# A change to a kernel

A Trainium2 kernel in Tile. Each change is traced through the code before it is run; then its result is given, and at the end why.

## The inputs

From the reference program:

~~~python
D_MODEL = 1024
BATCH = 1
SEQ = 512
DEPTH = 1
HEAD_DIM = 64
NSA_HEADS = D_MODEL // (2 * HEAD_DIM)
NSA_KV_GROUPS = max(1, NSA_HEADS // 4)
NSA_HPG = NSA_HEADS // NSA_KV_GROUPS
NSA_CMP_LEN = 32
NSA_CMP_STRIDE = 16
NSA_CMP_HID = 128
NSA_SEL_BLOCK = 64
NSA_SEL_TOP = 16
NSA_WINDOW = 512
NSA_Q_CHUNK = 64
MOBA_HEADS = D_MODEL // (2 * HEAD_DIM)
MOBA_BLOCK = 256
MOBA_TOP = 3
MOBA_Q_CHUNK = 32
N_EXPERTS = 32
TOP_K = 4
D_FF = 1024
SWIGLU_LIMIT = 7.0
SWIGLU_ALPHA = 1.702
MOE_BLOCK = 128
EPS = 1e-6
NEG = -1e30
FORCE_SCORE = 1e4
NSA_W = NSA_HEADS * HEAD_DIM
NSA_KV_W = NSA_KV_GROUPS * HEAD_DIM
MOBA_W = MOBA_HEADS * HEAD_DIM
MIX_W = NSA_W + MOBA_W
IN_WIDTHS = (NSA_W, NSA_KV_W, NSA_KV_W, NSA_KV_W, NSA_KV_W, NSA_KV_W, NSA_KV_W,
             3 * NSA_HEADS, MOBA_W, MOBA_W, MOBA_W)
IN_W = sum(IN_WIDTHS)
_gather_blocks = jax.vmap(jax.vmap(lambda blocks, idx: blocks[idx]))
CONV_C = 1024
CONV_W = 31
FOX_HEADS = 16
FOX_HD = 64
Q_BLOCK = 128
def setup_inputs(seed=0):
    out = dict(first_inputs(seed))
    for name, value in second_inputs(seed + 1).items():
        if name != "x":
            out[name + "_2"] = value
    return out
def setup_inputs(seed=0):
    import zlib
    import numpy as np
    out = dict(_drawn_inputs(seed))
    spreads = {}
    factors = {'ln1_g': 7.255,
     'ln2_g': 2.974,
     'nsa_q_gain': 8.0,
     'nsa_k_gain': 8.0,
     'moba_q_gain': 8.0,
     'moba_k_gain': 8.0,
     'router_b': 3.07,
     'exp_b1': 7.301,
     'exp_b2': 34.404,
     'norm1_g_2': 3.031,
     'conv_ln_g_2': 19.917,
     'conv_ln_b_2': 21.136,
     'normf_g_2': 8.233,
     'conv_b_2': 8.0,
     'norm2_g_2': 7.295}
    for name, (base, spread) in spreads.items():
        noise = np.random.default_rng([zlib.crc32(name.encode()), seed]).standard_normal(out[name].shape)
        drawn = base * np.exp(spread * noise) if base else spread * noise
        out[name] = jnp.asarray(drawn.astype(out[name].dtype))
    for name, factor in factors.items():
        out[name] = (out[name] * factor).astype(out[name].dtype)
    return out
~~~

## The kernel

This version passes the check below. Parts that the changes do not touch are left out, as marked.

~~~python
import itertools
import math
from contextlib import ExitStack
import numpy as np
import concourse.bacc as bacc
import concourse.bass as bass
import concourse.tile as tile
from concourse import mybir
from concourse.bass_utils import run_bass_kernel_spmd
F = mybir.dt.float32
FR = mybir.dt.float32r
BF = mybir.dt.bfloat16
# ... lines 13 to 15 left out
OP = mybir.AluOpType
AX = mybir.AxisListType
PSUM = bass.MemoryType.PSUM
NEG = -1e30
S, D = 512, 1024
TB, KC = 4, 8
# ... lines 22 to 33 left out
class Model:
    def __init__(self, tc, A, out):
        self.tc, self.nc, self.A, self.out = tc, tc.nc, A, out
# ... lines 37 to 39 left out
    def pool(self, name, bufs=1, side=None, space=None):
        kw = {}
        if side:
            kw["side"] = side
        if space is not None:
            kw["space"] = space
        p = self.tc.alloc_tile_pool(name=name, bufs=bufs, **kw)
        self.open.append(p)
        return p
    def close(self, *pools):
        for p in pools:
            p.release()
            self.open.remove(p)
# ... lines 53 to 56 left out
    def setup(self):
        nc, A = self.nc, self.A
        self.cst = c = self.pool("cst")
        self.per = self.pool("per")
        tc = self.tc
        self.x1_d = tc.dram_tile([S, D], F, name="x1_d")
        self.x_d = tc.dram_tile([S + CAP, D], F, name="x_d")
# ... lines 64 to 66 left out
        for tb in range(TB):
# ... lines 68 to 89 left out
    def x_tiles(self):
        self.xp = [self.per.tile([128, 2 * D], F, name="xt", bufs=2).rearrange("p (t d) -> p t d", t=2)
                   for _ in range(2)]
        self.xt = [self.xp[tb // 2][:, tb % 2] for tb in range(TB)]
# ... lines 94 to 96 left out
    def col(self, name, n=8):
        o = COLS[name]
        return self.colv[:, o:o + n]
    def split(self, hi, lo, src, hi_eng="a"):
        nc = self.nc
        if hi_eng == "a":
            nc.scalar.activation(hi, src, AF.Copy)
        else:
            nc.vector.tensor_copy(hi, src)
        nc.vector.tensor_tensor(lo, src, hi.bitcast(F), op=OP.subtract)
# ... lines 107 to 109 left out
        nc.tensor.matmul(ps, lh, rh, start=start, stop=False)
        nc.tensor.matmul(ps, lh, rl, start=False, stop=False)
        nc.tensor.matmul(ps, ll, rh, start=False, stop=stop)
    def transpose_in(self, psp, src, tb, hT, tag="tr", bufs=None):
        nc = self.nc
        for kq in range(2):
            ps = psp.tile([128, 4, 128], F, name="tr", tag=tag, bufs=bufs)
            for k in range(4):
                kk = kq * 4 + k
                nc.tensor.transpose(ps[:, k], src[:, kk * 128:(kk + 1) * 128], self.ident)
            hi, lo = (t[:, kq * 4:kq * 4 + 4, tb * 128:(tb + 1) * 128] for t in hT)
# ... lines 121 to 128 left out
    def rms_rows(self, pool, src, junk, n=TB):
        nc = self.nc
        ss = pool.tile([128, n], F, name="ss", bufs=2)
        for tb in range(n):
# ... lines 133 to 140 left out
        nc.scalar.activation(rs, ss, AF.Ln, bias=self.eps, scale=1.0 / D)
        nc.scalar.activation(rs, rs, AF.Exp, scale=-0.5)
# ... lines 143 to 148 left out
    def stream(self, pool, chunks, bufs=3, ahead=2, three=False):
        nc = self.nc
        raw, spl = {}, {}
        chunks = list(chunks)
# ... lines 153 to 155 left out
                raw[i] = pool.tile([128, KC, n], F, name="sraw", bufs=bufs)[:, :, :chunks[i].shape[2]]
                nc.sync.dma_start(raw[i], chunks[i])
        def split(i):
            if i < len(chunks):
                r = raw.pop(i)
                spl[i] = tuple(pool.tile([128, KC, n], FR, name=f"s{x}", bufs=ahead + 1)[:, :, :r.shape[2]]
                               for x in "hl")
                nc.scalar.activation(spl[i][0], r, AF.Copy)
                (self.low or nc.vector).tensor_tensor(spl[i][1], r, spl[i][0].bitcast(F), op=OP.subtract)
                load(i + bufs)
        for i in range(bufs):
            load(i)
        yield
        for i in range(ahead):
            split(i)
        yield
        if three:
            split(2)
            yield [spl.pop(i) for i in range(3)]
            for i in range(3, 3 + ahead):
                split(i)
            yield
        for i in range(3 if three else 0, len(chunks)):
            split(i + ahead)
            yield spl.pop(i)
    def zT(self, ps, w, hT):
        for k in range(KC):
            self.mm3(ps, [t[:, k] for t in w], [t[k] for t in hT], k == 0, k == KC - 1)
# ... lines 184 to 190 stand in the diff
            for tb in range(TB):
                nc.tensor.transpose(p2[:, tb * 128:tb * 128 + 128], t[:, tb * 128:tb * 128 + 128], self.ident)
            nc.scalar.activation(dst, p2.rearrange("p (t c) -> p t c", t=TB), AF.Copy)
# ... lines 194 to 201 stand in the diff
        def rest():
            p2 = mm()
            nc.tensor.matmul(p2[:, :n], self.blk, sq[:, :n], start=True, stop=True)
            rr = pool.tile([128, 512], F, name="rr", bufs=bufs)
            nc.scalar.activation(rr[:, :n], p2[:, :n], AF.Ln, bias=self.eps, scale=1.0 / 64)
            nc.scalar.activation(rr[:, :n], rr[:, :n], AF.Exp, scale=-0.5)
            t, r = sq[:, :n], rr[:, :n]
            nc.scalar.activation(t, r, AF.Square, scale=0.125)
# ... lines 210 to 215 stand in the diff
        for f in later:
            f()
    def ada_load(self, pool, g, a, bufs):
        t = pool.tile([128, 512], F, name="adaw", bufs=bufs)
        self.nc.sync.dma_start(t, self.A["ada_w"][a * 128:a * 128 + 128, g * 512:(g + 1) * 512])
        return t
    def ada_step(self, acc, src, k):
        nc, sil = self.nc, self.sil[:, k:k + 1]
        if k == 0:
            nc.vector.tensor_scalar(acc, src, sil, None, op0=OP.mult)
        else:
            nc.vector.scalar_tensor_tensor(acc, src, sil, acc, op0=OP.mult, op1=OP.add)
    def ada_sums(self, pool, gs, done, lag=4):
        nc = self.nc
        parts = [(g, a) for g in gs for a in range(KC)]
# ... lines 231 to 234 left out
        def step(i):
# ... lines 236 to 246 left out
            if k == lag - 1 and i > lag:
                done(g - 1, st.pop(g - 1))
        def last():
            done(gs[-1], st.pop(gs[-1]))
        for i in range(2):
            load(i)
        return [lambda i=i: step(i) for i in range(len(parts))] + [lambda: None] * lag + [last]
    def block1(self):
        nc, A = self.nc, self.A
        self.ws = self.pool("ws1")
# ... lines 257 to 272 stand in the diff
        def banks(*names):
            it = itertools.cycle(names)
            def take():
                n = next(it)
                return psa.tile([128, 512], F, name=n, bufs=2 if n == "ot" else 1)
            return take
        mm, tile, small = banks("mm", "ot"), banks("acc", "pt0", "pt1"), banks("sc0", "sc1")
# ... lines 280 to 286 left out
        cT = self.col("c")
# ... lines 288 to 330 left out
        for tb in range(TB):
# ... lines 332 to 339 left out
        for tb in range(TB):
            for kq in range(2):
                ps = tile().rearrange("p (k n) -> p k n", k=4)
                for k in range(4):
                    kk = kq * 4 + k
# ... lines 345 to 380 left out
            for i in range(2):
                part(i, k)
# ... lines 383 to 388 stand in the diff
            ps = tile()
            self.zT(ps, next(w1), hT)
            return ps
        iq = pb.tile([128, TB, 32], I32, name="iq")
        nc.gpsimd.iota(iq, pattern=[[128, TB], [-16, 32]], base=0, channel_multiplier=1)
        dc, ok, neg = (pb.tile([128, TB, 32], F, name=n) for n in ("dc", "ok", "neg"))
# ... lines 395 to 397 left out
        nc.vector.tensor_scalar(dc, dc, 15.5, None, op0=OP.subtract)
        ea = self.pool("ea", side="right")
        cw2 = ea.tile([128, 2, 64], F, name="cw2")
        nc.sync.dma_start(cw2, A["nsa_cmp_w2"].rearrange("v p m -> p v m"))
        hid = ea.tile([128, 2, 2, 32], F, name="hid")
# ... lines 403 to 406 left out
        def compress(v):
            ps = tile_T()
            kvp = ea.tile([128, 16, 2, 32], F, name="kvp", bufs=2)
            for g in range(2):
                nc.vector.tensor_copy(kvp[:, :, g, 31], self.col("pos", 32)[:, v * 16:v * 16 + 16])
                z = ps[64 * g:64 * g + 64].rearrange("p (n l o) -> p o l n", l=8, o=2)
                for o in range(2):
                    for a in range(2):
                        dst, src = kvp[64 * o:64 * o + 64, 8 * a:8 * a + 8, g, :31], z[:, o, :, a:a + 31]
                        if o == g:
                            nc.scalar.activation(dst, src, AF.Copy)
                        else:
                            nc.vector.tensor_copy(dst, src)
            def rest():
                p2 = small()[:, :64].rearrange("p (g n) -> p g n", g=2)
                for l in range(16):
                    nc.tensor.matmul(p2, cw1[v][:, l], kvp[:, l], start=l == 0, stop=l == 15)
                u = ea.tile([128, 2, 32], F, name="gu", bufs=2)
                b = ea.tile([128, 1], F, name="gb", bufs=2)
                nc.vector.tensor_copy(b, p2[:, 0, 31:32])
                nc.scalar.activation(u, p2, AF.Identity, bias=b)
                self.gelu(ea, hid[:, v], u, [128, 2, 32])
            self.later.append(rest)
        def compressed():
# ... lines 431 to 437 stand in the diff
            nc.vector.tensor_copy(vcc, p2)
        def gates(pool):
            ps = tile_T()
            t = pool.tile([32, S], F, name="gT")
            nc.scalar.activation(t, ps[:32], AF.Copy)
            def turn():
                p2 = mm()
                for tb in range(TB):
                    nc.tensor.transpose(p2[:, tb * 32:tb * 32 + 32], t[:, tb * 128:tb * 128 + 128],
                                        self.ident[:32, :32])
                nc.scalar.activation(gat, p2[:, :128].rearrange("p (t c) -> p t c", t=TB)[:, :, :24], AF.Copy)
                self.sigmoid(gat, gat)
            self.later.append(turn)
        compress(0)
# ... lines 452 to 459 stand in the diff
        self.close(ea)
        pm = self.pm = self.pool("pm", side="right")
        self.g2 = pm.tile([128, D], F, name="g2")
        at = self.pool("at1", side="right")
        mm = banks("mm")
        def work():
            take = banks("acc", "ot")
            for i in range(-2, 15):
# ... lines 468 to 471 left out
                for k in range(KC):
                    self.mm3(ps, [t[:, k] for t in w], [t[k] for t in hT], k == 0, k == KC - 1)
                    if k < KC - 1:
                        yield
                if i < 0:
                    self.turned((vs, vw)[i], ps, at, mm)
                    yield
# ... lines 479 to 489 stand in the diff
        bias, pcT, turns = {}, {}, {}
        half = lambda i: slice(64 * i, 64 * i + 64)
# ... lines 492 to 508 stand in the diff
                nc.vector.tensor_tensor(w[:, i], ps, cb, op=OP.add)
            m = at.tile([128, 2, TB, 1], F, name="cm", bufs=2)
            full = [128, 2, TB, 32]
            nc.vector.tensor_reduce(m, w, axis=AX.X, op=OP.max)
            nc.vector.tensor_tensor(w, w, m.to_broadcast(full), op=OP.subtract)
            nc.scalar.activation(w, w, AF.Exp)
            nc.vector.tensor_reduce(m, w, axis=AX.X, op=OP.add)
            nc.vector.reciprocal(m, m)
            for i in range(2):
                nc.vector.tensor_tensor(m[:, i, :, 0], m[:, i, :, 0], gv[:, :, i, j, 0], op=OP.mult)
                nc.vector.tensor_tensor(w[:, i], w[:, i], ok, op=OP.mult)
            nc.vector.tensor_tensor(w, w, m.to_broadcast(full), op=OP.mult)
            w2 = at.tile([128, TB, 2, 32], F, name="cw2")
            nc.vector.tensor_copy(w2, w.rearrange("p i t n -> p t i n"))
            def turn():
                p2 = psa.tile([64, S], F, name="pt0")
                for qb in range(TB):
                    nc.tensor.transpose(p2[:, qb * 128:qb * 128 + 128], w2[:, qb].rearrange("p i n -> p (i n)"),
                                        self.ident)
                pcT[j] = at.tile([64, S], F, name="pcT", bufs=2)
                nc.scalar.activation(pcT[j], p2, AF.Copy)
            turns[j] = turn
# ... lines 531 to 538 stand in the diff
            return f
        units = []
        def add(q, k, v, j, **kw):
            for qb in range(TB):
                qs = slice(qb * 128, qb * 128 + 128)
# ... lines 544 to 550 stand in the diff
                        o=lambda i, key=kw["key"], qs=qs: ots[key][half(i), qs],
                        start=not kw["gated"], stop=br == len(k) - 1))
                    if kw["gated"] and br == 0:
                        def pre(j=j, qs=qs, key=kw["key"]):
                            for i in range(2):
                                r = slice(32 * i, 32 * i + 32)
                                nc.tensor.matmul(ots[key][half(i), qs], vcc[r], pcT[j][r, qs], start=True, stop=False,
                                                 tile_position=(32 * i, 64 * i))
                        units[-1]["pre"] = pre
            first = units[-TB * len(k)]
            first["begin"] = kw["begin"]
            if kw["gated"]:
                units[2 - TB * len(k)]["begin"] = lambda: turns[j]()
            first_pre = first.get("pre")
            def open_o(key=kw["key"], first_pre=first_pre):
                self.flush()
                ots[key] = psa.tile([128, S], F, name="ot", bufs=2)
                if first_pre:
# ... lines 569 to 579 stand in the diff
            abr[g] = at.tile([1, 512], F, name="abr")
            nc.scalar.dma_start(abr[g], A["ada_b"][:, 512 * g:512 * g + 512])
        def done(g, acc):
            if g == 9:
                bias_row(10)
            def f():
                ps = mm()
                if g < 10:
                    column(ps[:, :4], acc, self.one[:, :1])
                    columns(ps[:, :4], g)
                else:
                    cs = slice(512 * g - 5120, 512 * g - 4608)
                    nc.tensor.matmul(ps, self.one, acc, start=True, stop=False)
                    nc.tensor.matmul(ps, self.one[:1], abr[g], start=False, stop=True)
                    nc.scalar.activation(self.g2[:, cs], ps, AF.Copy)
                    if g == 10:
# ... lines 596 to 607 stand in the diff
            del todo[:m]
            if self.later:
                self.later.pop(0)()
# ... lines 611 to 615 left out
        for _ in W:
            pass
        self.flush()
        self.raw, self.xg = {}, {}
# ... lines 620 to 626 stand in the diff
        self.moe_start()
        psm = self.pool("psm1b", space=PSUM)
        mm = lambda: psm.tile([128, 512], F, name="mm", bufs=2)
        pso = self.pool("pso", space=PSUM)
        rw, rwa = (o1.tile([128, KC, 32], F, name=n) for n in ("rw", "rwa"))
        nc.scalar.dma_start(rw, A["router_w"].rearrange("(k p) n -> p k n", p=128))
        self.rb = pm.tile([128, 32], F, name="rb")
        nc.scalar.dma_start(self.rb, bcast_rows(A["router_b"], 32))
# ... lines 635 to 638 left out
        nc.vector.scalar_tensor_tensor(aff[:, 8:], mcol[:, 32:40], 1.0, self.col("ln2_g"), op0=OP.add, op1=OP.mult)
# ... lines 640 to 646 left out
        for j in range(8):
# ... lines 648 to 657 left out
            def turn(j=j, x1=x1, cols=cols):
                pl = pso.tile([128, TB, 32], F, name="pl")
                p2 = pso.tile([128, TB, 128], F, name="yt", bufs=2)
# ... lines 661 to 664 left out
                if j == 0:
                    nc.vector.tensor_copy(self.lg, pl)
                    pb = pso.tile([128, 32], F, name="pb")
# ... lines 668 to 686 left out
    def router(self):
        nc, A, c = self.nc, self.A, self.pm
# ... lines 689 to 721 left out
        for tb in range(TB):
            nc.vector.scalar_tensor_tensor(lg[:, tb], lg[:, tb], rs[:, tb:tb + 1], self.rb, op0=OP.mult, op1=OP.add)
        for tb in range(TB):
            nc.vector.max(mx[:, tb], lg[:, tb])
        for tb in range(TB):
# ... lines 727 to 733 left out
        ot = rt.tile([128, TB, 4, 2, 32], BF, name="ot")
        for tb in range(TB):
# ... lines 736 to 744 left out
        for tb in range(TB):
# ... lines 746 to 748 left out
        for tb in range(TB):
# ... lines 750 to 754 left out
        at = rt.tile([128, TB, 4, 128], BF, name="at")
        big = [128, 4, 128]
        pi = psr.tile([128, 2, 32], F, name="pi")
        for tb in range(TB):
# ... lines 759 to 763 left out
        for tb in range(TB):
# ... lines 765 to 782 left out
    def gates(self, psm, tok, cf, place, mx, oh, at, rank, io):
# ... lines 784 to 812 left out
        for tb in range(TB):
# ... lines 814 to 834 left out
        self.close(rt)
    def attend(self, units, pool, psp, scb=2, awb=2):
        nc = self.nc
        N = len(units)
        st = [None] * N
        def scores(u):
            if "begin" in u:
                u["begin"]()
            n = 128 * (u["qb"] + 1)
            s = dict(n=n, ps=[])
# ... lines 845 to 851 stand in the diff
            return s
        def soft(u, s):
# ... lines 854 to 856 left out
            for i in range(2):
                w = pool.tile([128, 512], F, name=f"aw{i}", bufs=awb)
                m = pool.tile([128, 1], F, name=f"am{i}", bufs=2)
                nc.vector.tensor_tensor_reduce(w[:, :n], s["ps"][i][:, :n], u["bias"](i), -1.0, 3e38,
                                               OP.add, OP.min, m)
                p = pool.tile([128, 512], F, name=f"ap{i}", bufs=3)
                nc.scalar.activation(p[:, :n], w[:, :n], AF.Exp, scale=-1.0, bias=m,
# ... lines 864 to 913 left out
    def moe_start(self):
        nc, A = self.nc, self.A
# ... lines 916 to 925 left out
        tiles = {}
# ... lines 927 to 954 left out
                self.raw[i] = self.per.tile([128, 2 * D], F, name="xt", bufs=2)
# ... lines 956 to 964 left out
    def moe_split(self, i, eng=None):
        nc = self.nc
        if i < 32 * 24:
            t, h = divmod(i, 2)
            src = self.raw[t][:, h * D:h * D + D]
            hi, lo = (self.ms.tile([128, D], FR, name=f"e{n}", bufs=5) for n in ("hi", "lo"))
# ... lines 971 to 977 left out
    def moe(self):
        nc, A = self.nc, self.A
# ... lines 980 to 993 left out
            return tuple(mo.tile([128, KC, 128], FR, name=f"xgT{i}", bufs=2) for i in "hl")
# ... lines 995 to 1015 left out
            sg = mo.tile([128, 512], F, name="sg", bufs=1)
# ... lines 1017 to 1026 left out
            hi, lo = (mo.tile([128, 4, 128], FR, name=f"gT{i}") for i in "hl")
# ... lines 1028 to 1118 left out
                        hi, lo = (mo.tile([128, 512], FR, name=f"gT{i}") for i in "hl") if n else \
                            (self.ms.tile([128, D], FR, name=f"e{i}", bufs=5)[:, :512] for i in ("hi", "lo"))
# ... lines 1121 to 1133 left out
        for tb in range(TB):
# ... lines 1135 to 1144 left out
    def overflow(self):
        nc, A, tc = self.nc, self.A, self.tc
        with tc.If(self.most > CAP):
# ... lines 1148 to 1150 left out
            for tb in range(TB):
# ... lines 1152 to 1154 left out
                for kq in range(2):
                    ps = pso.tile([128, 4, 128], F, name="otr")
                    for k in range(4):
                        kk = kq * 4 + k
# ... lines 1159 to 1168 left out
    def overflow_expert(self, ov, pso, hT, e):
        nc, A = self.nc, self.A
# ... lines 1171 to 1181 left out
        for tb in range(TB):
# ... lines 1183 to 1219 left out
    def norm_T(self, pool, psp, ss, gain, hT, tag="mm", bufs=None, first=None, each=None):
# ... lines 1221 to 1223 left out
        for tb in range(TB):
# ... lines 1225 to 1229 left out
        for k in range(KC):
# ... lines 1231 to 1236 left out
            hi, lo = (t[k] for t in hT)
# ... lines 1238 to 1254 left out
    def block2(self):
        nc, A = self.nc, self.A
        self.ws = self.pool("ws", side="right")
        self.w2 = self.stream(self.ws, (A["w2"][i * 128:(i + 1) * 128].rearrange("p (k n) -> p k n", k=KC)
# ... lines 1259 to 1265 stand in the diff
        nc.vector.memset(one, 1.0 / D)
        cp = b2.tile([96, S], BF, name="cpart")
        R = b2.tile([96, S], BF, name="R")
# ... lines 1269 to 1271 left out
        mm = lambda: psm.tile([128, 512], F, name="mm", bufs=3)
# ... lines 1273 to 1275 left out
        self.norm_T(nt, psn, ss, self.col("n1g"), hT, first=lambda: next(self.w2),
                    each=self.along(mm(), hT, self.w2))
        self.close(psn, nt)
        at = self.pool("at2", side="right")
        psa = self.pool("psa2", space=PSUM)
        fm = self.col("foxmask", 34)
# ... lines 1282 to 1285 left out
        def tile_T(src=hT):
            ps = mm()
            self.zT(ps, next(self.w2), src)
            return ps
        def forget():
# ... lines 1291 to 1296 left out
            nc.scalar.activation(lf[1], lf[1], AF.Ln, bias=1.0)
            nc.vector.scalar_tensor_tensor(lf[0], lf[0], 0.0, lf[1], op0=OP.min, op1=OP.subtract)
            nc.vector.memset(lf[1], 0.0)
            nc.vector.tensor_tensor_scan(lf[2], lf[0], lf[1], 0.0, OP.add, OP.add)
            bt = conv[3].bitcast(BF)[:96, :S]
            c = lf[2][:96]
            nc.vector.tensor_copy(cp, c)
            for i in (1, 2):
                nc.vector.tensor_tensor(c, c, cp if i == 1 else bt, op=OP.subtract)
                nc.vector.tensor_copy(bt, c)
                nc.vector.tensor_copy(cp[32 * i:32 * i + 32], bt[32 * i:32 * i + 32])
            nc.vector.tensor_scalar(R, cp, fm[:96, 0:1], fm[:96, 1:2], op0=OP.mult, op1=OP.add)
        def value(j):
# ... lines 1310 to 1319 stand in the diff
            nc.vector.tensor_scalar(o, z[:, :S], taps[:, 31 * j:31 * j + 1], self.col("conv_b")[:, j:j + 1],
                                    op0=OP.mult, op1=OP.add)
# ... lines 1322 to 1325 left out
            if j == 1:
                todo.append(lambda: nc.gpsimd.tensor_tensor(total, conv[0], o, op=OP.add))
# ... lines 1328 to 1333 left out
        def gate(dst):
            nc.scalar.activation(dst, tile_T(), AF.Tanh, scale=0.5)
        sgb = []
        def work():
# ... lines 1338 to 1346 stand in the diff
                yield
                yield
            for j in range(8):
                gate(v[j])
                yield
            for j in range(8):
                gate(sgb[j])
                yield
        L = [None] * 8
        def make(j):
            L[j] = at.tile([96, 2, S], BF, name="L", bufs=2)
            for i in range(2):
                h = 2 * j + i
                nc.vector.tensor_scalar(L[j][:, i], cp, fm[:96, 2 + 2 * h:3 + 2 * h], fm[:96, 3 + 2 * h:4 + 2 * h],
                                        op0=OP.mult, op1=OP.add)
        def evac(j, ot):
            def f():
                q[j], k[j] = again("q", j), again("k", j)
                nc.scalar.activation(q[j], ot, AF.Copy)
                nc.vector.tensor_tensor(k[j], ot, q[j].bitcast(F), op=OP.subtract)
            return f
        units = []
        half = lambda i: slice(64 * i, 64 * i + 64)
        for j in range(8):
# ... lines 1371 to 1385 stand in the diff
        W = work()
        for _ in range(4):
# ... lines 1388 to 1394 stand in the diff
        self.flush()
        self.low = None
        while todo:
            background(6)
        self.close(psa, at)
# ... lines 1400 to 1404 left out
        cv = list(conv)
        ps = psl.tile([128, S], F, name="lsum", bufs=2)
        next(W)
        nc.tensor.matmul(ps, one, total, start=True, stop=True)
# ... lines 1409 to 1412 left out
        ps = psl.tile([128, S], F, name="lsum", bufs=2)
# ... lines 1414 to 1429 left out
        def norm(j):
            u = cv[j]
            nc.vector.tensor_tensor(u, u, lf[1], op=OP.mult)
            nc.scalar.activation(u, u, AF.Identity, scale=self.col("conv_ln_g")[:, j:j + 1],
                                 bias=self.col("conv_ln_b")[:, j:j + 1])
            sg = silu[j] = pl.tile([128, S], F, name="sg", bufs=6)
            nc.scalar.activation(sg, u, AF.Tanh, scale=0.5)
            nc.vector.scalar_tensor_tensor(sg, sg, 1.0, u, op0=OP.add, op1=OP.mult)
        def split(j):
            sg = silu[j]
            conv[j] = again("conv", j)
            nc.scalar.activation(hT[0][j], sg, AF.Copy, scale=0.5)
            nc.vector.scalar_tensor_tensor(conv[j], sg, 0.5, hT[0][j].bitcast(F), op0=OP.mult, op1=OP.subtract)
        silu = {}
        ahead = 0
        for _ in W:
# ... lines 1446 to 1465 left out
        for j in range(8):
# ... lines 1467 to 1469 left out
            def turn(j=j, t=t):
                p2 = psl.tile([128, TB, 128], F, name="lsum", bufs=2)
# ... lines 1472 to 1498 left out
        self.psa = self.pool("psa6", space=PSUM)
        self.uraw, self.usp, self.act = {}, {}, {}
        self.done = 0
# ... lines 1502 to 1507 left out
    def split_u(self, i, eng):
        if i < 128:
            r = self.uraw.pop(i)
            hi = self.du.tile([128, KC, 128], FR, name="uh", bufs=2)
            lo = self.du.tile([128, KC, 128], FR, name="ul", bufs=2)
# ... lines 1513 to 1522 left out
        hi, lo = self.usp.pop(i)
        ps = self.psa.tile([128, 384], F, name="a", bufs=2)
# ... lines 1525 to 1533 left out
        nc, A = self.nc, self.A
        self.peer_start()
        psp = self.pool("ps4", bufs=2, space=PSUM)
        mm = lambda: psp.tile([128, 512], F, name="mm")
# ... lines 1538 to 1542 left out
                         each=self.along(psp.tile([128, 512], F, name="mm"), hT, self.w2))
# ... lines 1544 to 1552 left out
        keys = {}
        def load_keys(h):
            keys[h] = pq.tile([128, 2, 128], F, name="keys", bufs=2)
# ... lines 1556 to 1608 left out
        def ranks(h, tb=every):
# ... lines 1610 to 1612 left out
        def codes(h, eng, tb=every):
            eq, _, code = (t[:, tb] for t in st[h])
            eng.tensor_tensor(eq, eq, code[:, :, None, :].to_broadcast(eq.shape), op=OP.mult)
        def gather(h, tb=every):
# ... lines 1617 to 1704 left out
        at = self.done
# ... lines 1706 to 1740 left out
    def peer(self):
        nc, A, pp = self.nc, self.A, self.pp
# ... lines 1743 to 1754 left out
        def split(i):
            if i < 128:
                r = raw.pop(i)
                hi = dn.tile([128, D], FR, name="vh", bufs=2)
                lo = dn.tile([128, D], FR, name="vl", bufs=2)
                nc.scalar.activation(hi, r, AF.Copy)
                nc.vector.tensor_tensor(lo, r, hi.bitcast(F), op=OP.subtract)
                spl[i] = hi, lo
                load(i + 2)
# ... lines 1764 to 1791 left out
            ah, al = (dn.tile([128, 384], FR, name=f"a{x}", bufs=2) for x in "hl")
            self.split(ah, al, a)
            return ah, al
        def second(i, a):
            hi, lo = spl.pop(i)
# ... lines 1797 to 1816 left out
        done = 0
        half = [slice(512 * n, 512 * n + 512) for n in range(2)]
        ss4, rs4 = (dn.tile([128, TB], F, name=n) for n in ("ss", "rs"))
        ss, rs = ([t[:, (i + 1) % 4:(i + 1) % 4 + 1] for i in range(TB)] for t in (ss4, rs4))
        def add(tb):
            x = self.xt[tb]
            if tb < 3:
                for n in range(2):
                    nc.vector.tensor_tensor(x[:, half[n]], x[:, half[n]], out[tb][n], op=OP.add)
            else:
                nc.vector.tensor_tensor(x, x, acc, op=OP.add)
            junk = dn.tile([128, D], F, name="vr", bufs=2)
            nc.scalar.activation(junk, x, AF.Square, accum_out=ss[tb])
            y = dn.tile([128, D], F, name="gu", bufs=NG)
            if tb == 2:
                self.rms_end(dn, ss4[:, :2], rs4[:, :2])
                for i in (3, 0):
                    store(i, y4[i])
            (nc.vector if tb == 2 else nc.gpsimd).tensor_tensor(y, x, g, op=OP.mult)
            nc.scalar.activation(rs[tb], ss[tb], AF.Ln, bias=self.eps, scale=1.0 / D)
            nc.scalar.activation(rs[tb], rs[tb], AF.Exp, scale=-0.5)
            return y
# ... lines 1839 to 1867 left out
        for tb in (3, 0, 1, 2):
            y4[tb] = add(tb)
        self.rms_end(dn, ss4[:, 2:], rs4[:, 2:])
        for tb in (1, 2):
            store(tb, y4[tb])
        self.close(psp, dn, self.dx, self.psa, self.du, pp)
    def sigmoid(self, out, z):
        nc = self.nc
        nc.vector.tensor_scalar(out, z, -80.0, None, op0=OP.max)
        nc.scalar.activation(out, out, AF.Exp, scale=-1.0)
        nc.vector.tensor_scalar(out, out, 1.0, None, op0=OP.add)
        nc.vector.reciprocal(out, out)
    def gelu(self, pool, out, u, shape):
# ... lines 1881 to 1883 left out
        nc.vector.tensor_scalar(t, t, 0.044715, 1.0, op0=OP.mult, op1=OP.add)
        nc.vector.tensor_tensor(t, t, u, op=OP.mult)
        nc.vector.tensor_scalar(t, t, 2 * math.sqrt(2 / math.pi), None, op0=OP.mult)
        self.sigmoid(t, t)
        nc.vector.tensor_tensor(out, t, u, op=OP.mult)
COLS = {}
def ktile(a):
    return np.ascontiguousarray(a.reshape(8, 128, -1).transpose(1, 0, 2).reshape(128, -1))
def layout(inp):
    f = lambda n: np.asarray(inp[n])
    col = lambda v: np.ascontiguousarray(v.reshape(-1, 128).T)
    parts, off = [], 0
    def put(name, a):
        nonlocal off
        COLS[name] = off
        parts.append(a)
        off += a.shape[1]
    put("c", col(f("c")[0]))
    put("ln1_g", col(f("ln1_g")[0]))
    put("ada_b", col(f("ada_b")[0, :5120]))
    put("ln2_g", col(f("ln2_g")[0]))
    put("n1g", col(f("norm1_g_2")))
    put("n2g", col(f("norm2_g_2")))
    two = lambda v: np.concatenate([v, v]).reshape(128, 1)
    put("nqg", two(f("nsa_q_gain")[0]))
    put("nkg", two(f("nsa_k_gain")[0]))
    put("mqg", two(f("moba_q_gain")[0]))
    put("mkg", two(f("moba_k_gain")[0]))
# ... lines 1912 to 1914 left out
    for n in ("conv_b", "conv_ln_g", "conv_ln_b"):
        put(n, col(f(n + "_2")))
    put("fox_bf", np.tile(f("fox_bf_2"), 8).reshape(128, 1))
    p = np.arange(128) % 32
    fm = np.zeros((128, 34), np.float32)
# ... lines 1920 to 1923 left out
    out = {"colv": np.ascontiguousarray(np.concatenate(parts, 1))}
    out["x"] = f("x")[0]
    w = f("w_in")[0]
    cut = lambda a, o, j=0: a[:, o + 128 * j:o + 128 * j + 128]
    wq = w[:, :512].reshape(1024, 2, 4, 64).transpose(0, 2, 1, 3).reshape(1024, 512)
    chunks = [cut(w, o) for o in (512, 640, 768, 1024)] + [cut(wq, 0)]
    chunks += [np.tile(w[:, 1280:1304], (1, 6))[:, :128], cut(w, 896), cut(w, 1152)] + [cut(wq, 0, j) for j in (1, 2, 3)]
    for j in range(4):
        chunks += [cut(w, o, j) for o in (1304, 1816, 2328)]
    wo = f("w_out")[0]
    wo = np.concatenate([wo[:512].reshape(2, 4, 64, D).transpose(1, 0, 2, 3).reshape(512, D), wo[512:]], 0)
    chunks += [cut(wo, 0, j) for j in range(8)]
    out["w1"] = np.concatenate([ktile(a) for a in chunks], 0)
    out["router_w"], out["router_b"] = f("router_w")[0], f("router_b")
    w1 = f("exp_w1")[0].reshape(32, 4, 2, 128, 2, 2, 512).transpose(0, 5, 1, 3, 2, 4, 6).reshape(32, 8, 128, 2048)
    w2 = f("exp_w2")[0].reshape(32, 4, 2, 128, 1024).transpose(0, 1, 3, 2, 4).reshape(32, 4, 128, 2048)
    out["exp_w"] = np.concatenate([w1, w2], 1).reshape(32 * 12 * 128, 2048)
    out["exp_b"] = np.concatenate([f("exp_b1")[0], f("exp_b2")[0]], 1)
# ... lines 1942 to 1945 left out
    chunks = [np.tile(w[:, 5120:5136], (1, 8))]
    for j in range(8):
        chunks += [cut(w, o, j) for o in (2048, 3072, 4096, 1024, 0)]
    for a, o, n in ((w, 5136, 8), (w, 6160, 8), (f("w_fox_out_2"), 0, 8), (f("w_conv_out_2"), 0, 8),
                    (f("w_out_2"), 0, 8), (f("peer_wq_2"), 0, 16)):
        chunks += [cut(a, o, j) for j in range(n)]
# ... lines 1952 to 1955 left out
    ks = np.stack([f("peer_k1_2"), f("peer_k2_2")])
# ... lines 1957 to 1981 left out
~~~

## The check

Each version is built for the chip and then run in the instruction-level simulator with its race detector on. The run must end, and the outputs must be finite and agree with the reference within bounds. A version can fail by a data race, a semaphore race, a deadlock, NaN or inf, wrong values, a read of memory that it has not written, or a refusal by the build. The simulator fills memory that was never written with NaN and refuses most reads of bytes that still belong to an earlier tile. Tile gives a tile its slot at its first write; tiles of one tag take their slots in the order in which the code first writes them, while other ready work may be reordered; a deadlock over slots is found when the kernel is built.

## Change 1, to the kernel above

~~~diff
--- before.py
+++ after.py
@@ -184,7 +184,7 @@
         self.flush()
     def turned(self, dst, ps, pool, mm, after=None):
         nc = self.nc
-        t = pool.tile([128, S], F, name="vT", bufs=1)
+        t = pool.tile([128, S], F, name="hn")
         nc.scalar.activation(t, ps, AF.Copy)
         def turn():
             p2 = mm()
@@ -194,8 +194,25 @@
             if after:
                 after()
         self.later.append(turn)
-    def head_norm(self, pool, mm, ps, gain, out, n=512, bufs=1):
+    def split_queries(self, A, src, scale=1.0):
         nc = self.nc
+        for i in range(2):
+            h, o = slice(64 * i, 64 * i + 64), slice(64 - 64 * i, 128 - 64 * i)
+            nc.scalar.activation(A[i][h], src[h], AF.Copy, scale=scale)
+            nc.vector.scalar_tensor_tensor(A[i][o], src[h], scale, A[i][h].bitcast(F), op0=OP.mult, op1=OP.subtract)
+    def split_keys(self, B, L, src):
+        nc = self.nc
+        for i in range(2):
+            h, o = slice(64 * i, 64 * i + 64), slice(64 - 64 * i, 128 - 64 * i)
+            nc.scalar.activation(B[i][h], src[h], AF.Copy)
+            nc.scalar.activation(B[i][o], src[h], AF.Copy)
+            nc.vector.tensor_tensor(L[i][h], src[h], B[i][h].bitcast(F), op=OP.subtract)
+    def zero_other(self, L):
+        for i in range(2):
+            self.nc.vector.memset(L[i][64 - 64 * i:128 - 64 * i].bitcast(F), 0.0)
+    def head_norm(self, pool, mm, ps, gain, done, n=512, bufs=1):
+        nc = self.nc
+        out = pool.tile([128, 512], F, name="hn")[:, :n]
         sq = pool.tile([128, 512], F, name="sq", bufs=2)
         nc.scalar.activation(sq[:, :n], ps, AF.Square)
         nc.scalar.activation(out, ps, AF.Copy, scale=-0.5)
@@ -210,6 +227,7 @@
             nc.vector.scalar_tensor_tensor(t, p2[:, :n], 64e-6, t, op0=OP.add, op1=OP.mult)
             nc.vector.scalar_tensor_tensor(r, t, -3.0, r, op0=OP.add, op1=OP.mult)
             nc.vector.scalar_tensor_tensor(out, out, gain, r, op0=OP.mult, op1=OP.mult)
+            done(out)
         self.later.append(rest)
     def flush(self):
         later, self.later = self.later, []
@@ -257,16 +275,20 @@
         w1 = self.stream(self.ws, (A["w1"][i * 128:(i + 1) * 128].rearrange("p (k n) -> p k n", k=KC)
                                    for i in range(31)), three=True)
         pa = self.pool("p1a")
-        qn, qm, km = ([pa.tile([128, S], F, name=f"{n}{j}") for j in range(4)] for n in ("qn", "qm", "km"))
+        two = lambda p, n: [p.tile([128, S], FR, name=f"{n}{i}") for i in range(2)]
+        qn, qm = ([two(pa, f"{n}{j}_") for j in range(4)] for n in ("qn", "qm"))
         cat = [None] * 8, [None] * 8
         mcol = pa.tile([128, 40], F, name="mcol")
         self.sil = pa.tile([128, 8], F, name="sil")
         qg = pa.tile([128, 2], F, name="qg")
         pb = self.pool("p1b")
-        ks, kw = (pb.tile([128, S], F, name=n) for n in ("ks", "kw"))
         vs, vw, *vm = (pb.tile([128, TB, 128], F, name=f"v{i}") for i in range(6))
         gat = pb.tile([128, TB, 24], F, name="gat")
-        kcT = pb.tile([128, 32], F, name="kcT")
+        kcT = [pb.tile([128, 32], F, name=f"kcT{i}") for i in range(2)]
+        def keys_twice(src):
+            for i in range(2):
+                for o in range(2):
+                    nc.vector.tensor_copy(kcT[i][64 * o:64 * o + 64], src[64 * i:64 * i + 64])
         vcc = pb.tile([64, 64], F, name="vcc")
         hT = self.new_hT()
         psa = self.pool("psa", space=PSUM)
@@ -383,6 +405,22 @@
         for k in range(4, KC):
             part(2, k)
         self.close(st)
+        nc.scalar.dma_start(self.x_d[S:, :], self.xt[0])
+        ks, kw = ([[t[:, 2 * i], t[:, 2 * i + 1]] for i in range(2)] for t in (
+            self.per.tile([128, 4, S], FR, name="xt", bufs=2) for _ in range(2)))
+        for K in (ks, kw):
+            self.zero_other(K[1])
+        pk = self.pool("p1k")
+        km = [None] * 4
+        queries = lambda A: lambda src: self.split_queries(A, src)
+        keys = lambda K: lambda src: self.split_keys(*K, src)
+        def parts(t, src):
+            self.split(*t, src)
+        def moba_keys(j):
+            def f(src):
+                km[j] = [pk.tile([128, S], FR, name=f"km{i}", bufs=2) for i in range(2)]
+                parts(km[j], src)
+            return f
         def tile_T():
             if pre:
                 return pre.pop(0)
@@ -431,7 +469,7 @@
             p2 = small()[:, :32]
             for g in range(2):
                 nc.tensor.matmul(p2[64 * g:64 * g + 64], cw2[:, 0], hid[:, 0, g], start=True, stop=True)
-            self.head_norm(ea, mm, p2, self.col("nkg", 1), kcT, 32, bufs=2)
+            self.head_norm(ea, mm, p2, self.col("nkg", 1), keys_twice, 32, bufs=2)
             p2 = small()[:64, :64]
             for g in range(2):
                 nc.tensor.matmul(p2[32 * g:32 * g + 32], hid[:, 1, g], cw2[:, 1], start=True, stop=True)
@@ -452,8 +490,8 @@
         next(w1)
         compress(1)
         for i, t in enumerate((ks, kw)):
-            self.head_norm(ea, mm, tile_T(), self.col("nkg", 1), t, bufs=2)
-        self.head_norm(ea, mm, tile_T(), qg[:, 0:1], qn[0], bufs=2)
+            self.head_norm(ea, mm, tile_T(), self.col("nkg", 1), keys(t), bufs=2)
+        self.head_norm(ea, mm, tile_T(), qg[:, 0:1], queries(qn[0]), bufs=2)
         compressed()
         gates(ea)
         self.flush()
@@ -479,11 +517,11 @@
                     continue
                 j, r = (i + 1, 0) if i < 3 else ((i - 3) // 3, i % 3 + 1)
                 if r == 0:
-                    self.head_norm(at, mm, ps, qg[:, 0:1], qn[j])
+                    self.head_norm(at, mm, ps, qg[:, 0:1], queries(qn[j]))
                 elif r == 1:
-                    self.head_norm(at, mm, ps, qg[:, 1:2], qm[j])
+                    self.head_norm(at, mm, ps, qg[:, 1:2], lambda src, j=j: parts(qm[j], src))
                 elif r == 2:
-                    self.head_norm(at, mm, ps, self.col("mkg", 1), km[j])
+                    self.head_norm(at, mm, ps, self.col("mkg", 1), moba_keys(j))
                 else:
                     self.turned(vm[j], ps, at, mm)
                 yield
@@ -492,17 +530,17 @@
         gv = gat.rearrange("p t (g j b) -> p t g j b", g=2, b=3)
         def biases(key, heads):
             self.flush()
-            bias[key] = at.tile([128, 2, 512], F, name="bias", bufs=2)
+            bias[key] = at.tile([128, 2, 512], F, name="bias")
             for i, h in enumerate(heads):
                 nc.vector.scalar_tensor_tensor(bias[key][:, i], self.dist, 2.0 ** -(h + 1), self.maskneg,
                                                op0=OP.mult, op1=OP.add)
         def begin(j):
             biases(j, (j, j + 4))
-            w = at.tile([128, 2, TB, 32], F, name="cw", bufs=2)
+            w = at.tile([128, 2, TB, 32], F, name="cw")
             for i in range(2):
                 ps = psa.tile([128, TB, 32], F, name=f"sc{i}")
                 for qb in range(TB):
-                    nc.tensor.matmul(ps[:, qb], qn[j][half(i), qb * 128:qb * 128 + 128], kcT[half(i)],
+                    nc.tensor.matmul(ps[:, qb], qn[j][i][:, qb * 128:qb * 128 + 128].bitcast(F), kcT[i],
                                      start=True, stop=True)
                 cb = at.tile([128, TB, 32], F, name="cb", bufs=2)
                 nc.vector.scalar_tensor_tensor(cb, dc, -(2.0 ** -(j + 4 * i + 1)), neg, op0=OP.mult, op1=OP.add)
@@ -531,8 +569,7 @@
         def evac(j, ot):
             def f():
                 m, n = divmod(j, 4)
-                hi = pa.tile([128, S], FR, name=("qn", "qm")[m] + str(n))
-                lo = pa.tile([128, S], FR, name=("lo", "km")[m] + str(n))
+                hi, lo = two(pa, f"{('qn', 'qm')[m]}{n}_")
                 nc.scalar.activation(hi, ot(), AF.Copy)
                 nc.vector.tensor_tensor(lo, ot(), hi.bitcast(F), op=OP.subtract)
                 cat[0][j], cat[1][j] = hi, lo
@@ -544,7 +581,7 @@
                 n = 128 * (qb + 1)
                 for br, (kk, vv) in enumerate(zip(k, v)):
                     units.append(dict(
-                        qb=qb, q=[q[half(i), qs] for i in range(2)], k=[kk[half(i), :n] for i in range(2)],
+                        qb=qb, qk=lambda i, q=q, kk=kk, qs=qs, n=n: kk(q, i, qs, n),
                         bias=lambda i, key=kw["key"], qb=qb: bias[key][:, i, 384 - 128 * qb:],
                         gate=gv[:, qb, :, j, br + 1] if kw["gated"] else None,
                         v=[[vv[:, kb, half(i)] for kb in range(TB)] for i in range(2)],
@@ -569,11 +606,17 @@
                     first_pre()
             first["pre"] = open_o
             units[-1]["after"] = evac(kw["key"], lambda key=kw["key"]: ots[key])
+        stacked = lambda K: lambda q, i, qs, n: [(q[i][:, qs], k[i][:, :n]) for k in K]
+        def three(j):
+            def f(q, i, qs, n):
+                (qh, ql), (kh, kl) = (t[half(i), qs] for t in q), (t[half(i), :n] for t in km[j])
+                return (qh, kh), (ql, kh), (qh, kl)
+            return f
         ots = {}
         for j in range(4):
-            add(qn[j], (ks, kw), (vs, vw), j, key=j, gated=True, begin=lambda j=j: begin(j))
+            add(qn[j], (stacked(ks), stacked(kw)), (vs, vw), j, key=j, gated=True, begin=lambda j=j: begin(j))
         for j in range(4):
-            add(qm[j], (km[j],), (vm[j],), j, key=4 + j, gated=False,
+            add(qm[j], (three(j),), (vm[j],), j, key=4 + j, gated=False,
                 begin=lambda j=j: biases(4 + j, (2 * j, 2 * j + 1)))
         abr = {}
         def bias_row(g):
@@ -596,12 +639,15 @@
                         bias_row(11)
             self.later.append(f)
         todo = self.ada_sums(at, range(4, 12), done)
-        nc.scalar.dma_start(self.x_d[S:, :], self.xt[0])
         W = work()
         n = 8
         for _ in range(n):
             next(W)
         for t, _ in enumerate(self.attend(units, at, psa, scb=1, awb=1)):
+            if t == 8 * TB:
+                self.x_tiles()
+                for tb in range(TB):
+                    nc.sync.dma_start(self.xt[tb], A["x"][tb * 128:(tb + 1) * 128, :])
             m = 2 - t % 2
             for f in todo[:m]:
                 f()
@@ -620,7 +666,7 @@
         self.order = order()
         for i in range(4):
             self.moe_load(i)
-        self.close(psa, at, pb)
+        self.close(psa, at, pk, pb)
         o1 = self.pool("o1")
         biases = self.moe_biases(o1)
         next(biases)
@@ -845,7 +891,9 @@
             for i in range(2):
                 ps = psp.tile([128, 512], F, name=f"sc{i}", bufs=scb)
                 extra = u.get("add")
-                nc.tensor.matmul(ps[:, :n], u["q"][i], u["k"][i], start=True, stop=extra is None)
+                pairs = u["qk"](i)
+                for a, (q, k) in enumerate(pairs):
+                    nc.tensor.matmul(ps[:, :n], q, k, start=a == 0, stop=extra is None and a == len(pairs) - 1)
                 if extra is not None:
                     nc.tensor.matmul(ps[:, :n], *extra(i), start=False, stop=True)
                 s["ps"].append(ps)
@@ -1259,7 +1307,8 @@
                                         for i in range(97)))
         next(self.w2)
         b2 = self.pool("b2")
-        q, k, v, conv = ([b2.tile([128, S], F, name=f"{n}{j}") for j in range(8)] for n in ("q", "k", "v", "conv"))
+        q, k, qk = [None] * 8, [None] * 8, [None] * 8
+        v, conv = ([b2.tile([128, S], F, name=f"{n}{j}") for j in range(8)] for n in ("v", "conv"))
         def again(n, j):
             return b2.tile([128, S], FR, name=f"{n}{j}")
         one = b2.tile([128, 128], F, name="one")
@@ -1310,10 +1359,10 @@
             self.turned(v[j].rearrange("p (t c) -> p t c", t=TB), tile_T(), at, mm)
         def convolve(j):
             ps = tile_T()
-            sg = at.tile([128, S], F, name="sg", bufs=2)
+            sg = at.tile([128, S], F, name="sg")
             nc.scalar.activation(sg, ps, AF.Tanh, scale=0.5)
             ps = tile_T()
-            z = at.tile([128, 30 + S], F, name="zc", bufs=4)
+            z = at.tile([128, 30 + S], F, name="zc", bufs=3)
             nc.gpsimd.memset(z[:, :30], 0.0)
             nc.vector.scalar_tensor_tensor(z[:, 30:], sg, 1.0, ps, op0=OP.add, op1=OP.mult)
             o = conv[j]
@@ -1338,9 +1387,14 @@
             forget()
             yield
             for j in range(8):
-                for t, sc in ((q, 0.125), (k, 1.0)):
-                    nc.scalar.activation(t[j], tile_T(), AF.Copy, scale=sc)
-                    yield
+                qk[j] = again("q", j), again("k", j), *(at.tile([128, S], FR, name=f"k{x}", bufs=2) for x in "hl")
+                qh, ql, kh, kl = qk[j]
+                ps = tile_T()
+                nc.scalar.activation(qh, ps, AF.Copy, scale=0.125)
+                nc.vector.scalar_tensor_tensor(ql, ps, 0.125, qh.bitcast(F), op0=OP.mult, op1=OP.subtract)
+                yield
+                self.split(kh, kl, tile_T())
+                yield
                 value(j)
                 yield
                 convolve(j)
@@ -1371,15 +1425,15 @@
             ot = psa.tile([128, S], F, name="ot")
             for qb in range(TB):
                 n = 128 * (qb + 1)
-                qs = slice(qb * 128, qb * 128 + 128)
+                sl = slice(qb * 128, qb * 128 + 128)
                 units.append(dict(
-                    qb=qb, q=[q[j][half(i), qs] for i in range(2)],
-                    k=[k[j][half(i), :n] for i in range(2)],
-                    add=lambda i, j=j, qs=qs, n=n: (L[j][:, i, qs], R[:, :n]),
+                    qb=qb, qk=lambda i, j=j, sl=sl, n=n: [(qk[j][a][half(i), sl], qk[j][b][half(i), :n])
+                                                 for a, b in ((0, 2), (1, 2), (0, 3))],
+                    add=lambda i, j=j, sl=sl, n=n: (L[j][:, i, sl], R[:, :n]),
                     bias=lambda i, qb=qb: self.maskneg[:, 384 - 128 * qb:], gate=None,
                     v=[[v[j][:, kb * 128 + 64 * i:kb * 128 + 64 * i + 64] for kb in range(TB)]
                        for i in range(2)],
-                    o=lambda i, ot=ot, qs=qs: ot[half(i), qs], start=True, stop=True))
+                    o=lambda i, ot=ot, sl=sl: ot[half(i), sl], start=True, stop=True))
             if j < 7:
                 units[-3]["begin"] = lambda j=j: make(j + 1)
             units[-1]["after"] = evac(j, ot)
@@ -1388,7 +1442,7 @@
             next(W)
         make(0)
         self.low = nc.gpsimd
-        for t, _ in enumerate(self.attend(units, at, psa, scb=1)):
+        for t, _ in enumerate(self.attend(units, at, psa, scb=1, awb=1)):
             for _ in range(2 if t % 4 == 2 else 1):
                 background(6)
                 next(W)
~~~

### Trace

1. Hunks in order.
 - `turned`: tile tag `vT` becomes `hn`.
 - New `split_queries`, `split_keys`, `zero_other`; `head_norm` takes its own `hn` tile and calls `done(out)`.
 - block1: `qn`, `qm` become FR pairs in `pa`; `kcT` becomes two tiles; `ks`, `kw` move into `per` slots of tag `xt`; pool `pk` holds `km`.
 - The `x_d[S:]` store moves earlier; `x_tiles()` and a reload of x come at `t == 8 * TB`.
 - `bias` and `cw` drop to one buffer; `evac` uses the pairs; units carry `qk`; `attend` loops over pairs.
 - block2: `q`/`k` become hi/lo tiles, `kh`/`kl` live in `at` with two buffers, `sg` has 1, `zc` 3, `awb=1`.

2. NSA algebra. `split_queries` puts hi of head i on partitions 64i..64i+63 and lo on the other 64. `split_keys` puts key hi on both halves of B[i], key lo on the own half of L[i], and `zero_other` writes 0 on the other half. q·B gives qh·kh + ql·kh; q·L gives qh·kl + ql·0. Every row of the 128 is written: own and other half for A and B, own half plus memset for L. For i=1, `64 - 64*i` is 0 and the end is 64, which is right. Only ql·kl is dropped, as in `mm3`.

3. Compressed scores: `kcT[i][64*o:...]` receives `src[64*i:...]` for o=0,1, so both halves hold group i's key. With q bitcast to F the product is (qh+ql)·k. Both operands are F, K=128, N=32. `qn[j][i]` exists with both halves, and the `flush` in `biases` runs any pending `done` first.

4. Operand legality. In `split_queries` the two SBUF inputs `src[h]` and `A[i][h]` start on the same partition, 0 or 64; only the output shifts. `split_keys` also has equal input starts. The Trainium skill's VectorE page warns of inputs in different quadrants; none occur here. In block2 `scalar_tensor_tensor(ql, ps, ...)` has one PSUM tensor input, which the PSUM page allows. The memset writes zeros through an F view of FR bytes; zero is exact in either reading.

5. Does `hn` with one slot deadlock? The hunk at line 184 shows `zT` ends with `self.flush()`, so each `tile_T` that runs `zT` empties `later` before the next `head_norm`. Sequence: ks `head_norm`; kw `tile_T` flushes ks; q0 `tile_T` flushes kw. Then `compressed()` calls `head_norm` with q0's `rest` still pending, so a second `hn` is written in code before the first one's last read.

6. Following that case: the second Copy waits for the first `hn`. The first `rest` needs `sq` (2 slots, both granted), `rr` (2 slots), and a bank of `mm`/`ot`; it writes `qn[0]`. None of these is held behind the second Copy. The second tile's PSUM source is an `sc` bank, and q0's `rest` uses no `sc`. The gates `zT` uses acc/pt0/pt1. Ready work may be reordered, so q0's `rest` frees the slot and no cycle forms.

7. `hn` in `at`: a work product takes eight `next(W)`. `self.later.pop(0)` runs one entry per t, and `ada_sums` adds about one per five t. The pacing of W is in left-out lines. The total is 17·8 = 136 steps, 8 done beforehand, so 128 over 48 units. Entries are popped faster than they come, and `biases` flushes too.

8. `km` has two slots per name. `km[2]` comes from i=10, finished at step 104, or 96 inside the loop. The last product (step 128) is wanted by unit 44, which suggests about three steps per unit and places `km[2]` near t=32. Units 32 to 35 read `km[0]`; a write that comes earlier waits for their score matmuls. Those need `qm[0]`, `km[0]` and the sc banks. At that point `ots[4]` can take one `ot` slot and i=11's product the `acc` bank; unit 35's scores need neither to be released. `km[3]` (i=13, about t=40) follows units 36 to 39. No cycle shows in the printed lines.

9. `three(j)` looks up `km[j]` when scores run, and `begin` has flushed, so the entry is set if its product was computed, as units already needed. `parts(qm[j], src)` binds j by default argument.

10. The `xt` slots: `[128, 4, S]` FR is 8192 bytes, equal to `[128, 2 * D]` F. `ks` and `kw` take both slots after the earlier x readers, the `x_d` DMA included, release them. At t=32, 33 yields have passed, so scores of units 0 to 31, the only readers of `ks`/`kw`, should be issued; the yield line is left out. The new x tiles wait for those reads, then load 128 rows each of `A["x"]`. Its consumers follow the loop and see `self.xt` rebound. Do they need a modified x? The residual sum comes later, and nothing printed changes x before.

11. `bias` with one slot: `begin` for the next head writes where the last `soft` of the old one reads. The write waits for those reads, and `soft` of the old units needs only scores already in sc0/sc1. New scores with `scb=1` wait for that anyway. `cw` is read into `cw2` before the next head's `cw`.

12. `evac` takes new tiles `qn{n}_0/1` after the last unit of j, whose scores and `begin` were the readers. The names match those of `two`.

13. Space in block1's attention: `pa` had 12 tiles plus four `lo`, now 16, equal at 32 KiB. `pb` loses 4096 and gains 128; `pk` adds 8192; `bias` gives back 4096 and `cw` 1024; `vT` swaps with `hn`. The net is -896 bytes. `ea` gains 2048 where the larger `at` has not opened. `pk` opens after `pb` and closes before it.

14. Block2 space: `kh`,`kl` +8192; `sg` -2048; `zc` -2176 with its padding to 32 bytes; `aw` -4096: net -128 bytes. The yields per j are unchanged: q, k, value, then two, so five; a group of four units makes five `next(W)`. `qk[j+1]` is set one head ahead, so two key slots suffice.

15. `zc` with three slots: five `background(6)` calls drain about 30 taps per head against about 31 added. The backlog stays below one head, so two z tiles live at most. `sg` is read at once. The q scale of 0.125 is exact and is applied to both hi and lo.

16. In `attend`, start is on a==0 and stop on the last pair unless `extra` follows; the bf16 extra accumulates into the same bank. sc0 and sc1 are separate banks, so groups do not clear each other's bits.

17. Weighing: the riskiest accesses are the second `hn` write in `compressed`, closed by `rest` needing nothing held behind it, and the `km` reuse, whose pacing is partly unprinted. Space, algebra and first writes hold up. The forecast is a pass, with the remaining doubt on a slot deadlock at build.

Verdict before the run: it passes the check (chance of passing: 82 in 100).

### Result

The version deadlocked.

~~~text
DeadlockException: Deadlock detected!
Tile sraw_723 (needed by I-724, InstDMACopy from kernel.py::157) is waiting for a slot of tag 'sraw' (without tag= or offset=, a tile's tag is its name) of pool 'ws1' (bufs=3); all of that tag's slots are held by sraw_528, sraw_550, sraw_662.
Tile hn_710 (needed by I-713, InstActivation from kernel.py::218) is waiting for a slot of tag 'hn' (without tag= or offset=, a tile's tag is its name) of pool 'ea' (bufs=1); all of that tag's slots are held by hn_703.
If the tiles on a line above must be live at the same time, raise bufs= for their tag or give some of them another tag.
  line 2022, in kernel: with tile.TileContext(nc) as tc, tc.manual_schedule():
~~~

## Trying a fix

The `hn` line of the message is the pair that step 5 raised and step 6 wrongly cleared: `hn_710` waits in `ea` (bufs=1) for `hn_703`, held by the norm of `qn[0]`. That norm's `rest` is still in `self.later` when `compressed()` calls `head_norm`. The kernel is built under `tc.manual_schedule()`, so the second Copy, I-713, stands in ScalarE's order before the Ln and Exp of the first `rest`, which must run before `hn_703` is free. The `sraw_723` line is likely the same stall, its splits being ScalarE Copies too. The change set it off by giving `head_norm` its own one-slot tile, while `sq` beside it has two. A repair must supply two slots in `ea`; passing `bufs` does so there and leaves `at` at one.

~~~diff
--- before.py
+++ after.py
@@ -213,5 +213,5 @@
     def head_norm(self, pool, mm, ps, gain, done, n=512, bufs=1):
         nc = self.nc
-        out = pool.tile([128, 512], F, name="hn")[:, :n]
+        out = pool.tile([128, 512], F, name="hn", bufs=bufs)[:, :n]
         sq = pool.tile([128, 512], F, name="sq", bufs=2)
         nc.scalar.activation(sq[:, :n], ps, AF.Square)
~~~

Every `head_norm` in `ea` already passes `bufs=2`, and at most two are pending there, so the second Copy no longer waits for the first `rest`. The cost is 2048 bytes per partition in `ea`, which closes before the larger `at` opens. The other risk is a fault hidden so far: `km` has two slots per name, and `km[2]` may be written before the scores of units 32 to 35 are issued; that pacing is left out. Chance of passing: 77 in 100.

The patched version deadlocked.

~~~text
DeadlockException: Deadlock detected!
Tile sraw_3004 (needed by I-3005, InstDMACopy from kernel.py::157) is waiting for a slot of tag 'sraw' (without tag= or offset=, a tile's tag is its name) of pool 'ws1' (bufs=3); all of that tag's slots are held by sraw_2357, sraw_2578, sraw_2759.
Tile km0_2935 (needed by I-2937, InstActivation from kernel.py::103) is waiting for a slot of tag 'km0' (without tag= or offset=, a tile's tag is its name) of pool 'p1k' (bufs=2); all of that tag's slots are held by km0_1767, km0_2348.
Tile sc0_3018 (needed by I-3019, InstMatmult from kernel.py::896) is waiting for a slot of tag 'sc0' (without tag= or offset=, a tile's tag is its name) of pool 'psa' (bufs=1); all of that tag's slots are held by sc0_2942.
If the tiles on a line above must be live at the same time, raise bufs= for their tag or give some of them another tag.
[cut]
~~~

### A second try, on top of the first

The first fault is gone: no `hn` line is printed, and the build gets to the `km` reuse, hidden before. `km0_2935` waits while `km0_1767` and `km0_2348` hold both slots; the rest of the message is cut. Three writers by then are `km[0]`, `km[1]` and `km[2]`. The gap to `sc0_2942` fits the `flush` in `biases` for unit 32, so `km[2]` likely comes before units 32 to 35, which read `km[0]`. Those need ScalarE work behind I-2937, whereas step 8 let the write simply wait. The change's two slots set it off. A repair must supply a third slot: 4096 bytes over both names. To pay for it, `sq` need not outlive the one-slot `hn` in `at`, and each `pcT` is last read before the next `turn`: 2048 bytes each.

~~~diff
--- before.py
+++ after.py
@@ -214,5 +214,5 @@
         nc = self.nc
         out = pool.tile([128, 512], F, name="hn", bufs=bufs)[:, :n]
-        sq = pool.tile([128, 512], F, name="sq", bufs=2)
+        sq = pool.tile([128, 512], F, name="sq", bufs=bufs)
         nc.scalar.activation(sq[:, :n], ps, AF.Square)
         nc.scalar.activation(out, ps, AF.Copy, scale=-0.5)
@@ -419,5 +419,5 @@
         def moba_keys(j):
             def f(src):
-                km[j] = [pk.tile([128, S], FR, name=f"km{i}", bufs=2) for i in range(2)]
+                km[j] = [pk.tile([128, S], FR, name=f"km{i}", bufs=3) for i in range(2)]
                 parts(km[j], src)
             return f
@@ -564,5 +564,5 @@
                     nc.tensor.transpose(p2[:, qb * 128:qb * 128 + 128], w2[:, qb].rearrange("p i n -> p (i n)"),
                                         self.ident)
-                pcT[j] = at.tile([64, S], F, name="pcT", bufs=2)
+                pcT[j] = at.tile([64, S], F, name="pcT")
                 nc.scalar.activation(pcT[j], p2, AF.Copy)
             turns[j] = turn
~~~

With three slots `km[2]` is written at once, and `km[3]`, 24 steps of `work` later, finds `km[0]` read by units 32 to 35. The additions and savings in space cancel, so the total of step 13 stands. The new risk is `pcT`: its next write comes with the scores two units into a head, and the last `pre` of the old head must be issued by then, which rests on unprinted lines. Block 2 has not been reached yet. Chance of passing: 70 in 100.

The patched version passed the check.

The run confirms that two `hn` slots in `ea` and three `km` slots per name cure both faults for the check; nothing was run on a chip. Both tries say that a repair must supply a further slot. That is too strict: it is enough that the old tile's readers be issued before the next tile's first write. A `self.flush()` before the norm in `compressed()` would be another way for `hn`, though no run tried it. The second try also names only ScalarE work behind I-2937. The scores of unit 32 had their slot, `sc0_2942`. The next scores need it freed by the `tensor_tensor_reduce` on VectorE, which the code writes after the subtraction that needs the result of I-2937. The exact place of that work in `attend` is in lines left out. That each `pcT` "is last read before the next `turn`" was a guess at left-out lines. No run tested the three hunks of the last try alone, so whether the space had to be paid for is not shown.

## Why change 1 failed

With fewer slots than tiles pending, the last read of the old tile must be issued before the first write of the next. For `hn` this comes from the code and the manual schedule, under which the blocked Copy on ScalarE holds back the `Ln` and `Exp` behind it, and with them the last read of the first tile; the first message shows that the build did not move them ahead. The old kernel had norms write `kcT` and `qn[0]` directly, with no shared tile.

`km` follows the same rule across engines: the score matmuls that free a slot must not depend on work, on any engine, that stands behind the blocked Copy or behind an instruction that needs its result. Before the change each `km` tile had a name of its own, so none waited for an earlier one.

On a chip. The build stops while the instructions are being ordered, so no program exists and nothing reaches a chip.

The trace in hindsight. Step 6 went wrong. Step 5 had found the exact pair: "a second `hn` is written in code before the first one's last read". Step 6 closed it with "Ready work may be reordered, so q0's `rest` frees the slot and no cycle forms". It checked banks and the `sq` and `rr` slots, but never set the second Copy and the `Ln` of `rest` side by side on ScalarE, where the writer comes first. That work may be reordered does not say that it will be. The same calls already pass `bufs=2`, which `rr` uses; that two norms are in flight there was in plain sight, while `hn` ignored `bufs`.

Step 8 made the same mistake with "a write that comes earlier waits for their score matmuls", and the second run shows it. Its own estimate, 96 steps in the loop at about three per unit, put `km[2]` near t=32, where the scores of units 32 to 35 could still be unissued. Waiting on later instructions can be a cycle, not a safeguard. Step 11 argues in the same way for `bias`; the patched version keeps one `bias` slot and passed, so the conclusion held, but not by that argument alone. Step 17 named both risky reuses and excused the first with step 6's error.

To carry over. When a result moves into a pool tile whose last reads sit in a deferred closure or in later units of a pipeline, count how many such tiles are pending at once, and require that the old tile's readers be issued before the next tile's first write wherever slots are fewer. Do not rely on reordering to get a reader ahead of a blocked writer, on its own engine or through work that depends on that engine.
